# A change to a kernel

A Trainium2 kernel in raw Bass. Each change is traced through the code before it is run; then its result is given, and at the end why.

## The inputs

From the reference program:

~~~python
D_MODEL = 1024
BATCH = 1
SEQ = 256
DEPTH = 2
GRID_W = 64
CTX_LEN = 256
HEAD_DIM = 64
ATTN_WIDTH = D_MODEL // 2
N_Q_HEADS = ATTN_WIDTH // HEAD_DIM
N_KV_HEADS = N_Q_HEADS // 4
GQA_GROUP = N_Q_HEADS // N_KV_HEADS
KV_WIDTH = N_KV_HEADS * HEAD_DIM
POOL_WINDOWS = (2, 4, 8, 16)
N_POOL_GROUPS = len(POOL_WINDOWS)
POOL_WIDTH = D_MODEL // 4
POOL_GROUP = POOL_WIDTH // N_POOL_GROUPS
N_FOURIER_GROUPS = 4
FOURIER_WIDTH = D_MODEL // 4
FOURIER_GROUP = FOURIER_WIDTH // N_FOURIER_GROUPS
MIX_WIDTH = ATTN_WIDTH + POOL_WIDTH + FOURIER_WIDTH
Q_END = ATTN_WIDTH
K_END = Q_END + KV_WIDTH
KV_END = K_END + KV_WIDTH
POOL_END = KV_END + POOL_WIDTH
IN_WIDTH = POOL_END + FOURIER_WIDTH
D_FF = -(-8 * D_MODEL // (3 * 256)) * 256
Q_BLOCK = 128
ROPE_THETA = 10000.0
EPS = 1e-6
DEPTH_2 = 1
D_MIX = D_MODEL
D_ATT = D_MIX // 2
ATT_HEAD_DIM = 64
ATT_HEADS = D_ATT // ATT_HEAD_DIM
D_MLSTM = D_MIX - D_ATT
MLSTM_HEADS = 4
MLSTM_HEAD_DIM = D_MLSTM // MLSTM_HEADS
def setup_inputs(seed=0):
    out = dict(first_inputs(seed))
    for name, value in second_inputs(seed + 1).items():
        if name != "x":
            out[name + "_2"] = value
    return out
def setup_inputs(seed=0):
    import zlib
    import numpy as np
    out = dict(_drawn_inputs(seed))
    spreads = {}
    factors = {'b_ada': 2.732,
     'g_mix': 4.772,
     'g_ffn': 2.847,
     'q_gain': 8.0,
     'k_gain': 8.0,
     'pool_scale': 6.508,
     'b_ada_2': 3.596,
     'norm1_g_2': 8.0,
     'conv_b_2': 64.0,
     'attn_out_g_2': 8.0,
     'mlstm_out_g_2': 8.0,
     'norm2_g_2': 8.0,
     'b_rg_2': 8.0,
     'b_re_2': 34.337,
     'norm_f_g_2': 8.755}
    for name, (base, spread) in spreads.items():
        noise = np.random.default_rng([zlib.crc32(name.encode()), seed]).standard_normal(out[name].shape)
        drawn = base * np.exp(spread * noise) if base else spread * noise
        out[name] = jnp.asarray(drawn.astype(out[name].dtype))
    for name, factor in factors.items():
        out[name] = (out[name] * factor).astype(out[name].dtype)
    return out
~~~

## The kernel

This version passes the check below. Parts that the changes do not touch are left out, as marked.

~~~python
import numpy as np
import concourse.bass as bass
from concourse import mybir
F32 = mybir.dt.float32
F32R = mybir.dt.float32r
BF16 = mybir.dt.bfloat16
I32 = mybir.dt.int32
U32 = mybir.dt.uint32
ALU = mybir.AluOpType
ACT = mybir.ActivationFunctionType
AX = mybir.AxisListType
D = 1024
# ... lines 13 to 16 left out
N_EXP = 32
# ... lines 18 to 20 left out
N_BLOCKS = N_EXP + N_EXTRA
# ... lines 22 to 32 left out
def constants():
# ... lines 34 to 58 left out
    for w, win in enumerate(WINDOWS):
# ... lines 60 to 91 left out
KB = 1024
SCRATCH = 128
BASE = 128 + SCRATCH
SLOTS = 10
# ... lines 96 to 99 left out
class Load:
    def __init__(self, slot, landed, fill):
        self.slot, self.landed, self.fill, self.used, self.after = slot, landed, fill, None, None
class Ring:
    def __init__(self, n):
        self.n, self.i, self.held, self.counts, self.inside, self.loads = n, 0, set(), [0] * n, [None] * n, []
    def plan(self, fill, hold=False, parts=1):
# ... lines 107 to 113 left out
        load = Load(k, self.counts[k], fill)
        load.after, self.inside[k] = self.inside[k], load
        self.loads.append(load)
        return load
class Tile:
    def __init__(self, parts, n, N, pair=None):
        self.parts, self.n, self.N, self.out, self.pair, self.bank, self.after = parts, n, N, None, pair, None, None
def fm(ap, k):
    return ap.rearrange("p (k n) -> p k n", k=k)
def block_program(nc, A):
    def sem(name):
        return nc.alloc_semaphore(name)
    def at(name, shape, dt, off):
        return nc.alloc_sbuf_tensor_at(name, shape, dt, offset=BASE + off)
    oX, oH, oG, oR, oZ, oS, oW = 0, 16 * KB, 48 * KB, 92 * KB, 156 * KB, 176 * KB, 176 * KB + 9888
    o2 = oG + 16 * KB
# ... lines 130 to 132 left out
    GH = at("GH", [128, HALF, 512], F32R, oG)
    GL = at("GL", [128, HALF, 512], F32R, oG + 22 * KB)
    def slot_at(k):
        return oR + 8 * KB * k if k < 8 else oW + 22 * KB + 8 * KB * (k - 8)
    R = [at(f"R{i}", [128, 2048], F32, slot_at(i)) for i in range(SLOTS)]
    WH = [at(f"WH{i}", [128, HALF, 128], F32R, oW + i * 11264) for i in range(2)]
    WL = [at(f"WL{i}", [128, HALF, 128], F32R, oW + i * 11264 + 5632) for i in range(2)]
    QT = at("QT", [128, 4, 512], F32, oZ)
    KTr = at("KTr", [128, 512], F32, oZ + 8 * KB)
    Z = at("Z", [128, 4, 128], F32, oZ + 10 * KB)
    ZF = at("ZF", [128, 4, 2, 256], F32, oZ + 12 * KB)
    FW = at("FW", [128, 2, 256], F32, oG + 6 * KB)
    ZP = [at(f"ZP{j}", [128, 536], F32, oG + (16 + 25 * j) * KB) for j in range(2)]
    ZS = [at(f"ZS{j}", [128, 536], F32, oG + 32 * KB + 2144 * j) for j in range(2)]
    TMP = [at(f"TMP{i}", [128, 512], F32, oZ + 2 * KB * i) for i in range(8)]
# ... lines 148 to 156 left out
    VR = at("VR", [128, 3, 128], F32, oG)
    AT = at("AT", [128, 512], F32, oG + 20 * KB)
    ATF = at("ATF", [128, 512], F32, oZ + 16 * KB)
    ER = at("ER", [128, 3, 32], F32, oZ + 18 * KB)
    ZT = [at(f"ZT{i}", [128, 512], F32, oG + 2 * KB * i) for i in range(3)]
    HSQ = [at(f"HSQ{q}", [128, 512], F32, oG + 6 * KB + 2 * KB * q) for q in range(5)]
    RSQ = at("RSQ", [128, 512], F32, oG + 22 * KB)
    RSK = at("RSK", [32, 512], F32, oG + 24 * KB)
    HPK = at("HPK", [128, 128], F32, oG + 26 * KB)
    HPR = at("HPR", [128, 2], F32, oG + 26 * KB + 512)
    MU = [at(f"MU{i}", [128, 256], F32, oG + 38 * KB + KB * i) for i in range(3)]
    P1 = [at(f"P{i}", [128, 512], F32, o) for i, o in enumerate(
        (oH + 18 * KB, oH + 20 * KB, oH + 22 * KB, oH + 8 * KB, oH + 10 * KB, oH + 12 * KB))]
    PT = [at(f"PT{i}", [128, 4, 256], F32, oH + 24 * KB + 4 * KB * i) for i in range(2)]
    M2H = at("M2H", [128, 8, 256], F32R, oG)
    M2L = at("M2L", [128, 8, 256], F32R, oG + 8 * KB)
# ... lines 173 to 177 left out
    SEL = at("SEL", [4, 4, 128], F32, o2 + 25792)
    BC = at("BC", [128, 16], F32, o2 + 27840)
    S1 = at("S1", [4, 1], F32, o2 + 27904)
    POSI = at("POSI", [128, 256], I32, oZ + 11 * KB)
    QA = at("QA", [128, 4, 256], F32, oZ)
    KA = at("KA", [128, 4, 256], F32, oZ + 4 * KB)
    VA = at("VA", [128, 2, 512], F32, oZ + 8 * KB)
    VM = at("VM", [128, 2, 512], F32, oZ + 12 * KB)
    OM = at("OM", [128, 4, 256], F32, oZ + 16 * KB)
    ZU = [XT[:, 0, 256:512], at("ZU1", [128, 256], F32, oG + 2 * KB)[:, :]]
    RT2 = [at(f"RTA{j}", [128, 256], F32, oG + KB * j) for j in range(2)]
    P2 = [at(f"PB{j}", [128, 256], F32, oG + (4 + j) * KB) for j in range(4)]
    PT2 = [at(f"PTB{j}", [128, 2, 256], F32, oG + (8 + 2 * j) * KB) for j in range(2)]
    RSA = at("RSA", [128, 256], F32, oG + 7 * KB)
    SQ = [at(f"SQ{j}", [128, 512], F32, oG + (12 + 2 * j) * KB) for j in range(2)]
    WT = at("WT", [128, 4, 256], F32, oZ)
    SWt = at("SWt", [128, 4, 256], F32, oZ + 4 * KB)
    QW = at("QW", [128, 4, 128], F32, oZ + 8 * KB)
    KW = at("KW", [128, 4, 128], F32, oZ + 10 * KB)
    CN = at("CN", [128, 4, 129], F32, oG + 4 * KB)
    HN = at("HN", [128, 4, 2, 128], F32, oG + 12 * KB)
# ... lines 199 to 202 left out
    WRS = at("WRS", [128, 8, 36], F32, oZ + 17920)
    CBR = at("CBR", [128, 36], F32, oZ + 19072)
    TS = at("TS", [128, 36], F32, oZ + 19232)
    TW = at("TW", [128, 8, 36], F32, oZ + 11 * KB)
    JK5 = at("JK5", [128, 256], F32, oZ + 8 * KB)
    ROWS5 = at("ROWS5", [8, 256], F32, oZ + 9 * KB)
    MSK = at("MSK", [128, 2, 16, 8], F32, oZ + 13 * KB)
# ... lines 210 to 213 left out
    RT = at("RT", [128, 1700], F32, oZ)
    INTS = at("INTS", [128, 32], I32, oZ + 6912)
    WS4 = at("WS4", [128, N_BLOCKS], F32, oZ + 7168)
    PW = at("PW", [128, 4, 128], F32, oG + 14 * KB)
# ... lines 218 to 221 left out
    G8T = at("G8T", [8, 128], F32, oG + 8 * KB)
    G2Q = at("G2Q", [128, 256], F32, oG + 9 * KB)
    FG = at("FG", [128, 1024], F32, oZ + 16 * KB)
    NFB = at("NFB", [128, 1024], F32, oG + 10 * KB)
# ... lines 226 to 230 left out
    HT = [at(f"HT{i}", [128, 4, 32], F32, oH + 26 * KB + 512 * i) for i in range(2)]
# ... lines 232 to 237 left out
    PS = [nc.alloc_psum_tensor(f"ps{i}", [128, 512], F32) for i in range(8)]
# ... lines 239 to 243 left out
    d_ring = [sem(f"d_ring{k}") for k in range(SLOTS)]
    d_cs, d_two2, d_vec2 = sem("d_cs"), sem("d_two2"), sem("d_vec2")
    d_res, d_vec, d_wp, d_two, d_wr, d_out = (sem(n) for n in ("d_res", "d_vec", "d_wp", "d_two", "d_wr", "d_out"))
    s_init, s_vt, s_xt, s_x0, s_sc = (sem(n) for n in ("s_init", "s_vt", "s_xt", "s_x0", "s_sc"))
    s_amm, s_at, s_atr, s_mod = (sem(n) for n in ("s_amm", "s_at", "s_atr", "s_mod"))
    s_adv, s_er = sem("s_adv"), sem("s_er")
    s_sqa, s_sqd, s_sqh, s_sum, s_ln, s_rstd, s_sg, s_t, s_affa, s_affp, s_hh, s_hl = (
        sem(n) for n in ("s_sqa", "s_sqd", "s_sqh", "s_sum", "s_ln", "s_rstd", "s_sg", "s_t", "s_affa", "s_affp", "s_hh", "s_hl"))
    s_wh, s_wl, s_mm, s_xr = (sem(n) for n in ("s_wh", "s_wl", "s_mm", "s_xr"))
    s_evi, s_ztr, s_z, s_pads = (sem(n) for n in ("s_evi", "s_ztr", "s_z", "s_pads"))
    s_hsq, s_hnm, s_hln, s_hex, s_hnd, s_rp, s_rope = (
        sem(n) for n in ("s_hsq", "s_hnm", "s_hln", "s_hex", "s_hnd", "s_rp", "s_rope"))
    s_sco, s_max, s_ex, s_rcp, s_nrm, s_tn, s_pt, s_pv = (
        sem(n) for n in ("s_sco", "s_max", "s_ex", "s_rcp", "s_nrm", "s_tn", "s_pt", "s_pv"))
    s_gh, s_gl, s_mx, s_zf, s_fm, s_pm = (sem(n) for n in ("s_gh", "s_gl", "s_mx", "s_zf", "s_fm", "s_pm"))
    s_silu, s_gu, s_fh, s_fl = (sem(n) for n in ("s_silu", "s_gu", "s_fh", "s_fl"))
    s_tab, s_cs, s_cv, s_cvs, s_gt, s_ao, s_m2h, s_m2l, s_mla, s_mld, s_mlp = (
        sem(n) for n in ("s_tab", "s_cs", "s_cv", "s_cvs", "s_gt", "s_ao", "s_m2h", "s_m2l", "s_mla", "s_mld", "s_mlp"))
    s_rtp, s_rta, s_rtd, s_zero, s_close, s_g2, s_rs, d_nf = (
        sem(n) for n in ("s_rtp", "s_rta", "s_rtd", "s_zero", "s_close", "s_g2", "s_rs", "d_nf"))
    s_mc, s_mn, s_num, s_hq, s_hr, s_hf, s_mt = (sem(n) for n in ("s_mc", "s_mn", "s_num", "s_hq", "s_hr", "s_hf", "s_mt"))
    s_cnt, s_acc = sem("s_cnt"), sem("s_acc")
    s_fd, s_fp, s_fq, s_r5, s_root = (sem(n) for n in ("s_fd", "s_fp", "s_fq", "s_r5", "s_root"))
    s_cvt, s_warm, s_wd, s_gn = sem("s_cvt"), sem("s_warm"), sem("s_wd"), sem("s_gn")
    s_kq, s_hbc, s_hpk, s_fs = sem("s_kq"), sem("s_hbc"), sem("s_hpk"), sem("s_fs")
    s_ints, s_fsq, s_fr, s_fo, s_half = (sem(n) for n in ("s_ints", "s_fsq", "s_fr", "s_fo", "s_half"))
    ring = Ring(SLOTS)
    def token_load(name):
        return ring.plan(lambda e, k: e.dma_start(R[k][:, :].rearrange("p (a d) -> p a d", a=2),
                                                  A[name][0].rearrange("(a p) d -> p a d", p=128)).then_inc(d_ring[k], 16))
    def column_load(src, c0, n):
        v = src.rearrange("(k p) n -> p k n", p=128)
        return ring.plan(lambda e, k: e.dma_start(fm(R[k][:, 0:8 * n], 8), v[:, :, c0:c0 + n]).then_inc(d_ring[k], 16))
    def down_load(src, k0, kn, c0):
        v = src.rearrange("(k p) n -> p k n", p=128)
        return ring.plan(lambda e, k: e.dma_start(fm(R[k][:, 0:kn * 256], kn), v[:, k0:k0 + kn, c0:c0 + 256])
# ... lines 280 to 282 left out
    def out_load(src, c0):
        lo, hi = pair_rows(src)
        rest = src[512:1024].rearrange("(k p) n -> p k n", p=128)
        def fill(e, k):
            dst = fm(R[k][:, :], 8)
            e.dma_start(dst[0:64, 0:4, :], lo[:, :, c0:c0 + 256]).then_inc(d_ring[k], 16)
            e.dma_start(dst[64:128, 0:4, :], hi[:, :, c0:c0 + 256]).then_inc(d_ring[k], 16)
            e.dma_start(dst[:, 4:8, :], rest[:, :, c0:c0 + 256]).then_inc(d_ring[k], 16)
        return ring.plan(fill, parts=3)
    def const_load(name, n):
        return ring.plan(lambda e, k: e.dma_start(R[k][:, 0:n], A[name]).then_inc(d_ring[k], 16), hold=True)
    tiles, ada = [], []
    ada_src = [A["w_ada"][0], A["w_ada"][1], A["w_ada_2"][0]]
    def ada_load(src):
        return ring.plan(lambda e, k: e.dma_start(R[k][:, :], src).then_inc(d_ring[k], 16))
# ... lines 298 to 302 left out
    def plan_ada(n):
        for a in range(len(ada), len(ada) + n):
            load = ada_load(ada_rows(ON_PE[a // 8], a % 8))
            load.used = (s_amm, multiplied(a))
            ada.append(load)
# ... lines 308 to 310 left out
    def plan_weighed(b, n):
        for k in range(n[0], n[1]):
            if k == 0 and len(VECTORS_OF[b]) == 2:
                weighed_into[b] = ring.plan(None, hold=True, parts=0)
                weighed_into[b].used = (s_amm, summed_up(b))
            src = ada_rows(b, k)
            load = ring.plan(lambda e, k, src=src: e.dma_start(R[k][:, :], src).then_inc(d_ring[k], 16), hold=(k == 0))
            weighings[0] += len(VECTORS_OF[b])
            load.used = (s_adv, weighings[0]) if k else (s_amm, summed_up(b))
            weighed[b, k] = (load, weighings[0])
    def give_back(b):
        for load in (weighed[b, 0][0], weighed_into.get(b)):
            if load is not None:
                ring.held.discard(load.slot)
    def plan_tiles(src, cols, N, fill=0, each=8):
        for j, c in enumerate(cols):
# ... lines 327 to 330 left out
            tiles.append(Tile([(load, 128 * (c // 128 % 2), 8)], 128, N[j] if isinstance(N, list) else N))
            load.used = (s_wl, t + 1)
            plan_ada(fill)
    def plan_queries(src, j, N):
        v = src.rearrange("(k p) n -> p k n", p=128)[:, :, 0:512].rearrange("p k (h c) -> p k h c", h=2)
        def fill(e, k):
            dst = R[k][:, :].rearrange("p (k h n) -> p k h n", k=8, h=2)
            for g in range(2):
                e.dma_start(dst[:, :, g, :], v[:, :, g, 128 * j:128 * j + 128]).then_inc(d_ring[k], 16)
        load = ring.plan(fill, parts=2)
        for x in range(2):
            tiles.append(Tile([(load, 128 * x, 8)], 128, N, pair=x))
        load.used = (s_wl, len(tiles))
    tok = [token_load("x"), token_load("ctx")]
    for load in tok:
        load.used = (s_xt, 8)
    plan_ada(8)
    consts, first_of, MIXED = [], {}, (6, 10)
    for i in range(2):
# ... lines 350 to 357 left out
        consts.append(const_load("k_mix", K_END))
# ... lines 359 to 365 left out
        consts[i].used = (s_mx, MIXED[i])
        first_of["out", i] = len(tiles)
        for c in range(4):
            load = out_load(A["w_out"][i], 256 * c)
            for j in range(2):
                tiles.append(Tile([(load, 128 * j, 8)], 128, N))
            load.used = (s_wl, len(tiles))
        ring.held = set()
        for half in range(2):
            first_of["gu", i, half] = len(tiles)
            for c in range(0, 1408, 256):
# ... lines 377 to 379 left out
                for j in range(n // 128):
                    for load in (gate, up):
                        tiles.append(Tile([(load, 128 * j, 8)], 128, N))
                        load.used = (s_wl, len(tiles))
# ... lines 384 to 393 left out
            for c in range(4):
                pair = [(down_load(A["w_down"][i], HALF * half + k0, kn, 256 * c), kn) for k0, kn in ((0, 6), (6, 5))]
                for j in range(2):
                    tiles.append(Tile([(load, 128 * j, kn) for load, kn in pair], 128, N))
                    for load, _ in pair:
                        load.used = (s_wl, len(tiles))
# ... lines 400 to 406 left out
    third, fourth = (ring.plan(None, hold=True, parts=0) for _ in range(2))
    column_of = {"qa": 0, "ka": 512, "va": 1024, "q": 1536, "k": 2048, "v": 2560, "o": 3072}
    halves = {}
    for j, (name, m) in enumerate(pieces):
        if name == "g":
            load = column_load(A["w_in_2"][0], 3584, 8)
            tiles.append(Tile([(load, 0, 8)], 36, 256))
        else:
# ... lines 415 to 417 left out
            tiles.append(Tile([(load, 128 * (m % 2), 8)], 128, 256))
        load.used = (s_wl, len(tiles))
# ... lines 420 to 424 left out
    third.used = (s_mm, first_of["out2"])
    fourth.used = (s_mm, first_of["out2"] + 3)
    ring.held = set()
# ... lines 428 to 444 left out
    for j, (name, m) in enumerate(pieces):
# ... lines 446 to 454 left out
    ROWS2 = {j: q for q, j in enumerate(j for j, (name, m) in enumerate(pieces) if name in ("va", "v"))}
    last_in = {}
    for t, tile in enumerate(tiles):
# ... lines 458 to 460 left out
        tile.after = last_in.get(tile.bank)
# ... lines 462 to 486 left out
        for dst, src in first_rows[odd::2]:
# ... lines 488 to 490 left out
        for dst, src in other_rows:
# ... lines 492 to 524 left out
    def pe_start(e):
        e.wait_ge(d_res, 16)
        for k in range(KT):
# ... lines 528 to 532 left out
            if k == 0:
                e.wait_ge(d_ring[tok[0].slot], tok[0].landed)
                e.wait_ge(d_ring[tok[1].slot], tok[1].landed)
            if k >= 4:
                e.wait_ge(s_x0, k - 3)
            for a in range(4):
                last = e.transpose(PS[k % 4][:, 128 * a:128 * a + 128],
                                   R[tok[a // 2].slot][:, 1024 * (a % 2) + 128 * k:1024 * (a % 2) + 128 * k + 128], ident)
# ... lines 541 to 545 left out
    def sp_mixer_weights(e, layer):
        if layer:
            e.wait_ge(s_mx, MIXED[0])
        for k, name in enumerate(("w_pool", "w_four")):
# ... lines 550 to 552 left out
    def pe_ada(e, a):
        load, k = ada[a], a % 8
        e.wait_ge(d_ring[load.slot], load.landed)
# ... lines 556 to 559 left out
        for g in range(4):
            last = e.matmul(PS[6][32 * g:32 * g + 32, :], SC[:, k, :], R[load.slot][:, 512 * g:512 * g + 512], start=(k == 0),
                            stop=(k == 7))
        last.then_inc(s_amm, 1)
    def weighed_sums(b):
        return [R[(weighed[b, 0][0] if x == 0 else weighed_into[b]).slot] for x in range(len(VECTORS_OF[b]))]
    def dve_weigh(e, b, k):
        load, done = weighed[b, k]
        sums, vectors = weighed_sums(b), VECTORS_OF[b]
        e.wait_ge(d_ring[load.slot], load.landed)
        if k == 0:
            for x in reversed(range(len(vectors))):
                if x:
                    e.wait_ge(*weighed_into[b].after.used)
                elif len(vectors) == 2:
                    e.wait_ge(s_adv, done - 1)
                e.tensor_scalar(sums[x][:, :], R[load.slot][:, :], SC[:, 0, vectors[x]:vectors[x] + 1], None, ALU.mult).then_inc(s_adv, 1)
            return
        e.wait_ge(s_adv, done - len(vectors))
        for x, v in enumerate(vectors):
            e.scalar_tensor_tensor(sums[x][:, :], R[load.slot][:, :], SC[:, k, v:v + 1], sums[x][:, :], ALU.mult, ALU.add)\
# ... lines 581 to 587 left out
    def pe_weighed(e, b):
# ... lines 589 to 592 left out
        for x, v in enumerate(vectors):
# ... lines 594 to 626 left out
        which, c = b // 3, 16 * (b % 3)
# ... lines 628 to 674 left out
    def pool_sums(e, n, N):
        e.wait_ge(*square_done(n, 1))
        for a, k in enumerate((0, 2, 3, 4, 5)):
# ... lines 678 to 684 left out
    def pe_sum(e, n, N):
        for c, (count, value) in enumerate(((s_acc, 5 * n), square_done(n, 6))):
# ... lines 687 to 702 left out
    def act_rstd(e, n, N, w):
# ... lines 704 to 706 left out
        for s, part in enumerate(parts):
            e.wait_ge(s_sum, summed(n, s))
            e.activation(rb[:, part], PS[5 - s][:, 0:part.stop - part.start], ACT.Ln, bias=EB[:, 0:1], scale=1.0 / D).then_inc(s_ln, 1)
        for s, part in enumerate(parts):
# ... lines 711 to 794 left out
    IN_ROOMS = more_rooms("WI", oG + 22 * KB, oG + 30 * KB)
    GU_ROOMS = more_rooms("WG", oG + 14 * KB, oG + 36 * KB)
    IN2_ROOMS = more_rooms("WJ", oG + 8 * KB, oG + 16 * KB)
    fours = {first_of["in", 0]: IN_ROOMS, first_of["in", 1]: IN_ROOMS, first_of["gu", 0, 0]: GU_ROOMS,
             first_of["gu", 1, 0]: GU_ROOMS, first_of["in2"]: IN2_ROOMS}
    def held(tag, load):
        return [at(f"{tag}{x}", [128, 8, 128], F32R, slot_at(load.slot) + 4 * KB * y) for y, x in enumerate("HL")]
    OUT2_ROOMS = [held("WQ", fourth)] + [[at(f"WO{j}{x}", [128, 8, 128], F32R, oH + 8 * KB * j + 4 * KB * y)
                                          for y, x in enumerate("HL")] for j in range(4)]
# ... lines 804 to 828 left out
    def views(t, k0, load, col, K, room):
        tile = tiles[t]
        if tile.n == 36:
            return (R[load.slot][:, 0:64].rearrange("p (k h n) -> p k h n", k=8, h=2),
                    room[:, 0:8, 0:64].rearrange("p k (h n) -> p k h n", h=2)[:, :, :, 0:4])
        if tile.pair is None:
            ncol = load_cols(load, K)
            return fm(R[load.slot][:, 0:K * ncol], K)[:, :, col:col + tile.n], room[:, k0:k0 + K, 0:tile.n]
        return (R[load.slot][:, :].rearrange("p (k h n) -> p k h n", k=8, h=2)[:, :, :, 64 * tile.pair:64 * tile.pair + 64],
                room[:, 0:8, :].rearrange("p k (h n) -> p k h n", h=2))
    def dve_high(e, t):
        if t == t2 + 2:
            e.wait_ge(*fourth.after.used)
        if room[t][2]:
            e.wait_ge(s_mm, room[t][2])
        load, col, K = tiles[t].parts[0]
        e.wait_ge(d_ring[load.slot], load.landed)
        w, H = views(t, 0, load, col, K, room[t][0])
        e.tensor_copy(H, w).then_inc(s_wd, 1)
    def act_split(e, t):
        if t == first_third:
            e.wait_ge(*third.after.used)
# ... lines 851 to 853 left out
        for load, col, K in tiles[t].parts:
            e.wait_ge(d_ring[load.slot], load.landed)
# ... lines 856 to 862 left out
        for load, col, K in tiles[t].parts:
# ... lines 864 to 876 left out
    def pe_begin(e, t):
# ... lines 878 to 880 left out
        elif tile.after is not None:
            e.wait_ge(*tiles[tile.after].out)
# ... lines 883 to 913 left out
    def pe_four(e, t0, xh, xl, ready):
        for j in range(4):
            if t0 + j in bank_free:
                e.wait_ge(*bank_free[t0 + j])
            elif tiles[t0 + j].after is not None:
                e.wait_ge(*tiles[tiles[t0 + j].after].out)
# ... lines 920 to 933 left out
    def pe_linear(e, t0, n, xh, xl, ready, after=None, mid=None, begun=0):
        for j in range(n):
# ... lines 936 to 943 left out
            if after is not None:
                after(j)
    def linear(split, e, t0, n, after=None, begun=0, then=None):
# ... lines 947 to 949 left out
        for j in range(n):
# ... lines 951 to 962 left out
            if after is not None:
                after(j)
    def act_linear(e, t0, n, after=None, begun=0, then=None):
        linear(act_split, e, t0, n, after, begun, then)
    def dve_linear(e, t0, n, after=None, begun=0, then=None):
        linear(dve_split, e, t0, n, after, begun, then)
# ... lines 969 to 990 left out
        src = bank_of(t)[:, 0:N]
# ... lines 992 to 1013 left out
    def pe_four_weights(e, i):
        kc = R[consts[i].slot]
        e.wait_ge(d_ring[consts[i].slot], consts[i].landed)
# ... lines 1017 to 1019 left out
        for j in range(2):
            for x, c in enumerate((K_CD, K_SD)):
# ... lines 1022 to 1044 left out
    def pool_windows(e, i):
# ... lines 1046 to 1048 left out
        kc = R[consts[i].slot]
# ... lines 1050 to 1059 left out
        e.wait_ge(d_ring[consts[i].slot], consts[i].landed)
# ... lines 1061 to 1089 left out
        src, n = head_job(i, q)
# ... lines 1091 to 1131 left out
        src, n = head_job(i, q)
# ... lines 1133 to 1135 left out
    def pe_turn_keys(e, i):
        kc = R[consts[i].slot]
        e.wait_ge(d_ring[consts[i].slot], consts[i].landed)
        e.wait_ge(s_hnd, 5 * i + 1)
        e.matmul(PS[5][:, 0:256], kc[:, K_R1:K_R1 + 128], KTr[:, 0:256], start=True, stop=True).then_inc(s_rp, 1)
    def pe_turn_queries(e, i, h):
        kc = R[consts[i].slot]
# ... lines 1143 to 1295 left out
    def pe_values(e, A, m):
# ... lines 1297 to 1304 left out
        for j in range(nk):
            for g in range(2):
                mm = e.matmul(bank[64 * g:64 * g + 64, 0:256], Z[:, 2 * st + j, 64 * g:64 * g + 64], PT[g][:, j, :], start=(j == 0),
                              stop=(j == nk - 1))
                if j == nk - 1:
                    mm.then_inc(s_pv, 1)
# ... lines 1311 to 1339 left out
    def pe_mix(e, i, op):
        kc, o = R[consts[i].slot], MIX[i].index(op)
# ... lines 1342 to 1486 left out
    def pe_values2(e, m):
# ... lines 1488 to 1493 left out
        for lo, hi, n in ((0, 128, 1), (128, 256, 2)):
            for j in range(n):
                for g in range(2):
                    c = 128 * m + 64 * g
                    mm = e.matmul(PS[7][64 * g:64 * g + 64, lo:hi], VA[:, j, c:c + 64], PT2[g][:, j, lo:hi], start=(j == 0),
                                  stop=(j == n - 1))
                    if hi == 256 and j == 1:
                        mm.then_inc(s_pv, 1)
# ... lines 1502 to 1574 left out
    def pe_layer(e, i):
# ... lines 1576 to 1580 left out
        def sums(n, key):
            def after(j):
# ... lines 1583 to 1589 left out
            return after
# ... lines 1591 to 1662 left out
    def dve_layer(e, i):
# ... lines 1664 to 1674 left out
        def residual(key, gate, n=None):
# ... lines 1676 to 1679 left out
            def after(j):
# ... lines 1681 to 1687 left out
            return after
# ... lines 1689 to 1735 left out
    def dve_sine_part(e):
# ... lines 1737 to 1739 left out
        for q, (c, src) in enumerate(((c1, ang), (c2, rr), (c3, rr))):
# ... lines 1741 to 1763 left out
        src = bank_of(t)[:, 0:256]
# ... lines 1765 to 1806 left out
    def dve_gates(e):
        t = first_of["in2"] + 4
        e.wait_ge(s_mm, t + 1)
        for x, dst in enumerate((GI, GF)):
            e.tensor_scalar(dst[:, :], bank_of(t)[32 * x:32 * x + 4, 0:256], EB[0:4, 4 + x:5 + x], None, ALU.add).then_inc(s_gt, 1)
    def pe_rotary2(e, m):
# ... lines 1813 to 1820 left out
        for x, src in enumerate((QA, KA)):
            last = e.matmul(PS[3 + 3 * (m % 2)][:, 256 * x:256 * x + 256], TWO[:, B_R2:B_R2 + 128], src[:, m, :], start=True, stop=True)
        last.then_inc(s_rp, 1)
    def dve_rotary2(e, m):
        e.wait_ge(s_rp, 6 + m + 1)
        e.wait_ge(s_cs, 2)
        for x, src in enumerate((QA, KA)):
# ... lines 1828 to 2050 left out
    def pe_gate_columns(e):
        e.wait_ge(s_mla, 5)
        e.wait_ge(s_z, 10)
        for x, src in enumerate((bb, em)):
# ... lines 2055 to 2057 left out
    def pe_decay(e):
# ... lines 2059 to 2061 left out
        for h in range(4):
            mm = e.matmul(PS[4 + h // 2][:, 256 * (h % 2):256 * (h % 2) + 256], SEL[:, h, :], nm, start=True, stop=True)
            if h % 2:
                mm.then_inc(s_mlp, 1)
# ... lines 2066 to 2113 left out
    def pe_out2_first(e):
        def begin(j):
            e.wait_ge(*((s_mla, 11) if j == 3 else tiles[tiles[t2 + j].after].out))
# ... lines 2117 to 2181 left out
    def pe_raw_logits(e, ks):
# ... lines 2183 to 2185 left out
        if k == KT - 1:
            last.then_inc(s_rtp, 1)
# ... lines 2188 to 2213 left out
    def act_second(e):
# ... lines 2215 to 2227 left out
        def after(j):
# ... lines 2229 to 2233 left out
        act_linear(e, first_of["out2"], 8, after, begun=4)
        act_row_squares(e, 3)
    def dve_second(e):
# ... lines 2237 to 2255 left out
        def after(j):
# ... lines 2257 to 2263 left out
        dve_linear(e, first_of["out2"], 8, after, begun=4)
        dve_row_roots(e)
    used_columns = [0]
    def small(*shape):
        n = int(np.prod(shape))
        ap = RT[:, used_columns[0]:used_columns[0] + n]
        used_columns[0] += n
        if len(shape) == 2:
            ap = ap.rearrange("p (a b) -> p a b", a=shape[0])
        elif len(shape) == 3:
            ap = ap.rearrange("p (a b c) -> p a b c", a=shape[0], b=shape[1])
        return ap
    LG, G8, MX, MXE = small(2, 36), small(2, 8), small(2, 8), small(2, 8)
    IX, IXE = small(2, 8), small(2, 8)
    EG, GW, GIF, OG, EP, E8 = small(2, 4), small(2), small(2), small(2, 4), small(2, 32), small(2, 8)
    R1, RD, WGT, IDF = small(2), small(2), small(2, 2), small(2, 2)
    AA, A01, PR = small(4, 32), small(2, 32), small(4, 32)
    PP, S0, S1b, BIG, GS, BLK, POS = (small(4) for _ in range(7))
    IND, XI, TX, BS, EIA = small(32), small(32), small(32), small(2, 32), small(32)
    GSB, PM = small(6, 4), small(N_BLOCKS)
    TJ = at("TJ", [128, 2, N_EXTRA, 32], F32, oG + 10 * KB)
    iota = TWO[:, B_IOTA:B_IOTA + 256]
    bmod = TWO[:, B_MOD:B_MOD + 128]
    w_src = (A["w1_2"][0], A["w3_2"][0], A["w2_2"][0])
    class Experts:
        def __init__(self, tag, base, n, rooms):
            self.base, self.n, self.rooms = base, n, rooms
            names = ("slot", "gath", "xg", "used", "u", "tu", "si", "h", "y", "st1", "st", "gb")
            (self.slot, self.gath, self.xg, self.used, self.u, self.tu, self.si, self.h, self.y, self.st1, self.st, self.gb) = (
                sem(f"s_{tag}_{name}") for name in names)
    LOADS = 6
    def expert_view(b, j):
        src = w_src[(0, 1, 0, 1, 2, 2)[j]]
        if j < 4:
            return src[b].rearrange("(p k) n -> p k n", k=8)[:, 4 * (j // 2):4 * (j // 2) + 4, :], 4
        return src[b][256 * (j - 4):256 * (j - 4) + 256].rearrange("(p k) n -> p k n", k=2), 2
    X0 = Experts("e", 0, N_EXP, [])
    MORE = ((o2 + 8320, (s_mld, 24)), *((oS + 6816 + 8 * KB * q, (s_mm, t2 + 2)) for q in range(3)), (oH + 8 * KB, (s_mm, t2 + 5)),
            (oG, (s_mm, N_TILES)), (oX, (s_rtp, 1)), (oX + 8 * KB, (s_rtp, 1)), (oZ + 8 * KB, (s_r5, 3)))
    ONCE = 4
    d_more = [sem(f"d_more{q}") for q in range(len(MORE))]
    R += [at(f"R{SLOTS + q}", [128, 2048], F32, off) for q, (off, _) in enumerate(MORE)]
    latest = {}
    for q in range(len(MORE)):
        latest[SLOTS + q] = Load(SLOTS + q, 0, None)
        latest[SLOTS + q].used = MORE[q][1]
    order = [(b, j) for b in range(N_EXP - 2) for j in range(LOADS)]
    order += [(N_EXP - 2 + x, j) for js in (range(4), range(4, 6)) for x in range(2) for j in js]
    def more_load(l, k):
        src, kn = expert_view(*order[l])
        landed_at = d_ring[k] if k < SLOTS else d_more[k - SLOTS]
        load = Load(k, latest[k].landed + 16, lambda e, k: e.dma_start(fm(R[k][:, :], kn), src).then_inc(landed_at, 16))
        load.after, latest[k] = latest[k], load
# ... lines 2317 to 2322 stand in the diff
    places = by_split[:4] + [third.slot, by_split[4], SLOTS, by_split[5]] + list(range(SLOTS + 1, SLOTS + ONCE)) + [fourth.slot]
# ... lines 2324 to 2332 stand in the diff
    class Count:
        def __init__(self, n):
            self.n = n
        def up(self):
            self.n += 1
            return 1
    at_step = {}
    SLOTS_MADE = 4
    RANKS, TOTALS = PS[7][:, 0:64], PS[6][:, 0:32]
    def pool_router(e):
        e.wait_ge(s_m2l, 8)
        e.memset(ZERO[:, :], 0.0).then_inc(s_zero, 1)
    def sp_final_gain(e):
        e.wait_ge(s_rtp, SLOTS_MADE)
        e.dma_start(FG[0:1, :], A["norm_f_g_2"].unsqueeze(0)).then_inc(d_nf, 16)
    def act_router(e):
        e.wait_ge(s_r5, 3)
        e.activation(RS5, RS5, ACT.Sqrt).then_inc(s_root, 1)
        e.wait_ge(s_root, 1)
        for g in range(4):
            for a in range(2):
                e.activation(H2T[:, a, :].rearrange("t (k p) -> t p k", k=8)[:, 32 * g:32 * g + 32, :],
                             PS[g][:, 256 * a:256 * a + 256].rearrange("t (p k) -> t p k", k=8), ACT.Copy, scale=RS5[:, a:a + 1])\
                    .then_inc(s_rta, 1)
        e.wait_ge(s_rtp, 2)
        e.activation(G8T[:, :], PS[5][0:8, 0:128], ACT.Copy).then_inc(s_g2, 1)
        e.wait_ge(s_rtd, at_step["eg"])
        e.activation(EG, EG, ACT.Exp).then_inc(s_rta, 1)
        e.wait_ge(s_rtd, at_step["r1"])
        e.activation(R1, R1, ACT.Exp).then_inc(s_rta, 1)
    def pe_stay_warm(e, n):
        for _ in range(n):
            e.matmul(PS[4][:, 0:256], ident, iota, start=True, stop=True)
    def pe_router(e):
        e.wait_ge(s_fd, 6)
        pe_stay_warm(e, 4)
        e.wait_ge(s_rtd, at_step["logits"])
        e.transpose(PS[5][0:8, 0:128], MOD[:, 2, 40:48, V2], ident).then_inc(s_rtp, 1)
        pe_stay_warm(e, 7)
        pe_counts(e)
    def pe_second_gates(e):
        e.wait_ge(s_g2, 1)
        e.wait_ge(s_rtd, at_step["pp"])
        for j in range(2):
            last = e.matmul(PS[6][:, 128 * j:128 * j + 128], TWO[0:8, B_PICK + 128 * j:B_PICK + 128 * j + 128], G8T[:, :],
                            start=True, stop=True)
        last.then_inc(s_rtp, 1)
    def act_second_gates(e):
        e.wait_ge(s_rtp, 3)
        e.activation(G2Q[:, :], PS[6][:, 0:256], ACT.Copy).then_inc(s_g2, 1)
    def pe_counts(e):
# ... lines 2384 to 2389 left out
    def pe_slots(e):
# ... lines 2391 to 2397 left out
        last.then_inc(s_rtp, 1)
    def dve_router(e):
# ... lines 2400 to 2407 left out
        e.wait_ge(s_rtp, 1)
# ... lines 2409 to 2465 left out
        e.scalar_tensor_tensor(BS[:, 1, :], XI, float(N_EXP - 1), iota[:, 0:32], ALU.add, ALU.subtract).then_inc(s_rtd, c.up())
# ... lines 2467 to 2499 left out
        e.wait_ge(s_rtp, 4)
# ... lines 2501 to 2533 left out
        S, g, cols = SLOT[B % 2], X.base // BATCH + B, slice(c0, c1)
# ... lines 2535 to 2555 left out
        for a in range(2):
            last = e.matmul(gather_bank(B, k)[:, 0:256], H2T[:, a, 128 * k:128 * k + 128], SLOT[B % 2][:, a, :], start=(a == 0),
                            stop=(a == 1))
        last.then_inc(X.gath, 1)
    def act_gather(e, X, B, k):
        e.wait_ge(X.gath, less(X, 8 * B + k) + 1)
        if B >= 2:
            e.wait_ge(X.used, LOADS * (8 * (B - 2) + 7) + 4)
        elif X is X0:
            e.wait_ge(X.used, 2 * LOADS)
        act_scaled(e, B, k, slice(0, 256), gather_bank(B, k)[:, 0:256]).then_inc(X.xg, 1)
    def pe_first_gather(e):
        e.wait_ge(s_rta, 8)
        e.wait_ge(X0.slot, 2)
        for k in range(KT):
            if k == 4:
                e.wait_ge(s_g2, 1)
            for a in range(2):
                last = e.matmul(PS[4 + k // 4][:, FIRST * (k % 4):FIRST * (k % 4) + FIRST], H2T[:, a, 128 * k:128 * k + 128], SLOT[0][:, a, 0:FIRST],
                                start=(a == 0), stop=(a == 1))
            if k % 4 == 3:
                last.then_inc(X0.gath, 1)
    def act_scaled(e, B, k, cols, src):
        return e.activation(XG[B % 2][:, k, cols], src, ACT.Identity, bias=SGX[:, 1, k:k + 1], scale=SGX[:, 0, k:k + 1])
    def act_first_gather(e):
        e.wait_ge(s_fd, 7)
        for k in range(KT):
            if k % 4 == 0:
                e.wait_ge(X0.gath, k // 4 + 1)
            last = act_scaled(e, 0, k, slice(0, FIRST), PS[4 + k // 4][:, FIRST * (k % 4):FIRST * (k % 4) + FIRST])
            if k % 4 == 3:
                last.then_inc(X0.xg, 1)
    def pe_rest_gather(e, p):
        n = 256 - FIRST
        e.wait_ge(X0.slot, 6)
        e.wait_ge(X0.xg, 2 + p)
        e.wait_ge(s_g2, 2)
        for x in range(2):
            k = 2 * p + x
            for a in range(2):
                last = e.matmul(PS[7][:, n * x:n * x + n], H2T[:, a, 128 * k:128 * k + 128], SLOT[0][:, a, FIRST:256], start=(a == 0),
                                stop=(a == 1))
        last.then_inc(X0.gath, 1)
    def act_rest_gather(e, p):
        n = 256 - FIRST
        e.wait_ge(X0.gath, 3 + p)
        for x in range(2):
            last = act_scaled(e, 0, 2 * p + x, slice(FIRST, 256), PS[7][:, n * x:n * x + n])
        last.then_inc(X0.xg, 1)
    def step_of(X, b, j):
        return order.index((b, j)) if X is X0 else LOADS * b + j
# ... lines 2607 to 2613 stand in the diff
        if b:
            e.wait_ge(X.u, b)
        x = XG[b // BATCH % 2][:, :, CAP * (b % BATCH):CAP * (b % BATCH) + CAP]
# ... lines 2617 to 2626 stand in the diff
    def act_gate_up(e, X, b):
        e.wait_ge(X.used, step_of(X, b, 3) + 1)
        if b >= 2:
            e.wait_ge(X.tu, b - 1)
        e.activation(U[b % 2][:, :].rearrange("p (k m) -> p m k", k=2), PS[4][:, 0:256].rearrange("p (m k) -> p m k", k=2), ACT.Copy)\
            .then_inc(X.u, 1)
    def pe_turned(e, X, b):
        e.wait_ge(X.u, b + 1)
        if b:
            e.wait_ge(X.h, b)
        elif X is X0:
            e.wait_ge(s_rtd, at_step["end"])
        for q in range(2):
            last = e.transpose(PS[5][:, 128 * q:128 * q + 128], U[b % 2][:, 128 * q:128 * q + 128], ident)
        last.then_inc(X.tu, 1)
    def turned_part(which):
        return PS[5][:, 0:256].rearrange("p (c w h s) -> p c w h s", c=2, w=2, h=2)[:, :, which, :, :]
    def by_chunk(ap):
        return ap.rearrange("p (h c) s -> p c h s", c=2)
    def act_hidden(e, X, b):
        e.wait_ge(X.tu, b + 1)
        if b:
            e.wait_ge(X.h, b)
        e.activation(by_chunk(SIL[:, :, :]), turned_part(0), ACT.Silu).then_inc(X.si, 1)
    def dve_hidden(e, X, b):
        e.wait_ge(X.si, b + 1)
        if b >= 2:
            e.wait_ge(X.used, LOADS * (b - 1))
        e.tensor_tensor(by_chunk(HT[b % 2][:, :, :]), turned_part(1), by_chunk(SIL[:, :, :]), ALU.mult).then_inc(X.h, 1)
    def pe_down(e, X, b):
        e.wait_ge(X.h, b + 1)
# ... lines 2658 to 2667 stand in the diff
        e.wait_ge(X.used, step_of(X, b, 5) + 1)
        if b >= 2:
            e.wait_ge(X.gb, b - 1)
        e.scalar_tensor_tensor(Y[b % 2][:, :], PS[6][:, 0:256], WS4[:, X.base + b:X.base + b + 1], G2Q[:, :], ALU.mult, ALU.mult)\
            .then_inc(X.y, 1)
    def dve_places(e, X, b):
        T, p = SB_T[b % 3], PM[:, X.base + b:X.base + b + 1]
        if b >= 3:
            e.wait_ge(X.gb, b - 2)
        e.tensor_scalar(T[:, :], GSR[:, 0, :], p, None, ALU.is_equal).then_inc(X.st1, 1)
        e.wait_ge(X.st1, b + 1)
        e.scalar_tensor_tensor(T[:, :], GSR[:, 1, :], p, T[:, :], ALU.is_equal, ALU.add).then_inc(X.st, 1)
    def pe_back(e, X, b):
        if b < 0:
            return
        e.wait_ge(X.y, b + 1)
        e.wait_ge(X.st, b + 1)
        for a in range(2):
            for g in range(4):
                r = slice(32 * g, 32 * g + 32)
                last = e.matmul(PS[g][:, 256 * a:256 * a + 256], SB_T[b % 3][r, 128 * a:128 * a + 128], Y[b % 2][r, :], start=False,
                                stop=False, skip_group_check=True)
        last.then_inc(X.gb, 1)
    def batches(X):
        return -(-X.n // BATCH)
    def gathers(X, b):
        if X is X0 and b < BATCH:
            return [(1, k) for k in ((), (), (0, 1), (2, 3), (4,), (5,), (6,), (7,))[b]]
        return [(b // BATCH + 1, b % BATCH)] if b // BATCH + 1 < batches(X) else []
    LAST = N_EXP - 1
    GAIN_IN = (26, 27)
    def pe_final_gain(e, h):
        e.wait_ge(d_nf, 16)
        if h:
            e.wait_ge(s_g2, 2 + h)
        e.matmul(PS[7][:, :], ONES[0:1, :], FG[0:1, 512 * h:512 * h + 512], start=True, stop=True).then_inc(s_gn, 1)
    def act_final_gain(e, h):
        e.wait_ge(s_gn, h + 1)
        e.activation(NFB[:, 512 * h:512 * h + 512], PS[7][:, :], ACT.Copy).then_inc(s_g2, 1)
    def pe_experts(e, X, stop):
        if X is X0:
            pe_first_gather(e)
        else:
            for k in range(8):
                pe_gather(e, X, 0, k)
        for b in range(stop):
            pe_gate_up(e, X, b)
            if X is X0 and b == 0:
                pe_second_gates(e)
                pe_slots(e)
            if X is X0 and b < 2:
# ... lines 2719 to 2776 left out
    def sp_extras(e):
        regs = {}
        for l in range(LOADS * N_EXTRA):
            b, j = l // LOADS, l % LOADS
            if l >= SLOTS:
                e.wait_ge(X1.used, l - SLOTS + 1)
            if j == 0:
                regs[b] = (e.value_load(INTS[0:1, b:b + 1], min_val=0, max_val=N_EXP - 1),
# ... lines 2785 to 2787 left out
            if j < 4:
                v, kn = src.rearrange("a (p k) n -> p (a k) n", k=8)[:, 4 * (j // 2):4 * (j // 2) + 4, :], 4
            else:
                v, kn = src[:, 256 * (j - 4):256 * (j - 4) + 256, :].rearrange("a (p k) n -> p (a k) n", k=2), 2
            e.dma_start(fm(R[l % SLOTS][:, :], kn), v, cond=on).then_inc(d_ring[l % SLOTS], 16)
        for k in range(SLOTS):
            e.wait_ge(d_ring[k], latest[k].landed + 16 * len(range(k, LOADS * N_EXTRA, SLOTS)))
# ... lines 2795 to 2811 left out
    def pe_crowded(e):
        pe_last(e)
        pe_back(e, X0, LAST)
        e.wait_ge(X0.gb, N_EXP)
# ... lines 2816 to 2820 left out
    def act_alone(e):
        act_last(e)
        act_final(e, X0, N_EXP)
    def act_crowded(e):
        act_last(e)
        e.wait_ge(X0.gb, N_EXP)
# ... lines 2827 to 2837 left out
    def dve_crowded(e):
        dve_last(e)
        e.wait_ge(X0.gb, N_EXP)
# ... lines 2841 to 2846 left out
    def sp_crowded(e):
        e.wait_ge(X0.gb, N_EXP)
# ... lines 2849 to 2883 left out
    with nc.Block() as block:
# ... lines 2885 to 2909 left out
        def _(e):
            pe_start(e)
            for k in range(KT):
                pe_first_sum(e, k)
            for a in range(8):
                pe_ada(e, a)
            pe_ada_turn(e, 0)
            pe_layer(e, 0)
            pe_layer(e, 1)
            pe_second(e)
            pe_router(e)
            pe_experts(e, X0, LAST - 1)
            where_crowded(e, pe_alone, pe_crowded)
        @block.gpsimd
        def _(e):
            pool_first_norm(e, lambda k: MOD[:, 0, k, 1:2])
            pool_windows(e, 0)
            pool_sum_columns(e)
            pool_sums(e, 1, 512)
            pool_sums(e, 2, 512)
            pool_windows(e, 1)
            pool_sums(e, 3, 256)
            pool_sums(e, 4, 256)
            pool_squares_a(e)
            pool_router(e)
        @block.sync
        def _(e):
            for load in tok:
                load.fill(e, load.slot)
            load_vectors(e, 1)
            for load in ring.loads[2:]:
                if load is ring.loads[12]:
                    sp_other_vectors(e)
                elif load is ring.loads[16]:
                    sp_rotary_table(e)
                    sp_mixer_weights(e, 0)
                elif load is tiles[first_of["gu", 0, 0] + 10].parts[0][0]:
                    sp_mixer_weights(e, 1)
                elif load is tiles[first_of["gu", 1, 0] + 10].parts[0][0]:
                    sp_positions(e)
                elif load is tiles[first_of["in2"] + 5].parts[0][0]:
                    sp_router_weights(e)
                elif load is gain_follows:
                    sp_final_gain(e)
                if load.fill is not None and load.after is not None:
                    e.wait_ge(*load.after.used)
                if load.fill is not None:
                    load.fill(e, load.slot)
            where_crowded(e, sp_alone, sp_crowded)
            e.wait_ge(d_nf, 16)
            for k in range(SLOTS):
                e.wait_ge(d_ring[k], latest[k].landed)
            for q in range(len(MORE)):
                e.wait_ge(d_more[q], latest[SLOTS + q].landed)
            e.wait_ge(d_res, 16)
            e.wait_ge(d_cs, 16)
            e.wait_ge(d_vec, N_VEC)
            e.wait_ge(d_vec2, N_MORE)
            e.wait_ge(d_wp, 256)
            e.wait_ge(d_two, 64)
            e.wait_ge(d_two2, 16)
            e.wait_ge(d_wr, 64)
_INS = ("x", "c", "ctx", "c_ctx", "w_ada", "b_ada", "g_mix", "g_ffn", "w_in", "q_gain", "k_gain", "w_pool",
        "pool_scale", "w_four", "w_out", "w_gate_up", "w_down", "c_2", "positions_2", "w_ada_2", "b_ada_2",
        "norm1_g_2", "w_in_2", "b_gate_2", "conv_w_2", "conv_b_2", "attn_out_g_2", "mlstm_out_g_2", "w_out_2",
        "norm2_g_2", "w_rg_2", "b_rg_2", "w_re_2", "b_re_2", "w1_2", "w3_2", "w2_2", "norm_f_g_2")
_OUTS = [((1, 256, 1024), "float32")]
def kernel(**inputs):
    import numpy as _np
    import concourse.bacc as _bacc
    from concourse import mybir as _mybir
    from concourse.bass_utils import run_bass_kernel_spmd as _run
    nc = _bacc.Bacc("TRN2", target_bir_lowering=False, num_devices=1, dynamic_dma_scratch_size=SCRATCH)
    arrays, args = {}, {}
    for name, a in [(n, inputs[n]) for n in _INS] + sorted(constants().items()):
        a = _np.ascontiguousarray(a)
        arrays[f"in_{name}_dram"] = a
        args[name] = nc.dram_tensor(f"in_{name}_dram", a.shape, _mybir.dt.from_np(a.dtype), kind="ExternalInput").ap()
    shape, dtype = _OUTS[0]
    args["out"] = nc.dram_tensor("out_0_dram", shape, _mybir.dt.from_np(_np.dtype(dtype)), kind="ExternalOutput").ap()
    block_program(nc, args)
    r = _run(nc, [arrays], core_ids=[0])
    return r.results[0]["out_0_dram"]
~~~

## The check

Each version is built for the chip and then run in the instruction-level simulator with its race detector on. The run must end, and the outputs must be finite and agree with the reference within bounds. A version can fail by a data race, a semaphore race, a deadlock, NaN or inf, wrong values, a read of memory that it has not written, or a refusal by the build. The simulator fills memory that was never written with NaN and refuses most reads of bytes that still belong to an earlier tile. The race detector takes semaphore waits and drains, with what follows from them, as order. Queue order serves between TensorE's matmuls and transposes, except in the row-tile case below; on another engine it does not order a compute instruction's write after an earlier compute instruction's read, whatever the distance. It also counts as data races, when nothing orders them, two engines on one PSUM bank and 32-partition quadrant, reads included; two matmuls from different row tiles of one tiling mode into one bank and quadrant; and two Pool instructions in which different Q7 cores both read or both write the same 16 partitions, the cores being counted from each operand's start partition. A wait on an engine's compute instruction covers its earlier compute instructions. Most reads of SBUF or PSUM bytes last written under another tensor's name are refused, padding included.

## Change 1, to the kernel above

~~~diff
--- before.py
+++ after.py
@@ -2317,6 +2317,21 @@
         load.used = (X0.used, l + 1)
         ring.loads.append(load)
         X0.rooms.append((k, landed_at, load.landed))
+    d_halves = sem("d_halves")
+    HALVES = [at(f"RH{x}", [128, 2, 512], F32, off) for x, off in enumerate((oG + 10 * KB, oZ + 16 * KB))]
+    def halves_load(l):
+        b, j = order[l]
+        src, kn = expert_view(b, j)
+        read_by = Load(SLOTS + len(MORE), 0, None)
+        read_by.used = (s_rtp, 1)
+        def fill(e, k):
+            for x in range(2):
+                e.dma_start(HALVES[x][:, :, :], src[:, 2 * x:2 * x + 2, :]).then_inc(d_halves, 16)
+        load = Load(SLOTS + len(MORE), 32, fill)
+        load.after, load.used = read_by, (X0.used, l + 1)
+        ring.loads.append(load)
+        X0.rooms.append((None, d_halves, 32))
+        return l
     for k in range(SLOTS):
         latest[k] = ring.inside[k]
     by_split = sorted((k for k in range(SLOTS) if k not in (third.slot, fourth.slot)), key=lambda k: latest[k].used[1])
@@ -2324,9 +2339,10 @@
     places += by_split[6:] + list(range(SLOTS + ONCE, SLOTS + len(MORE)))
     for l, k in enumerate(places):
         more_load(l, k)
+    in_halves = halves_load(len(places))
     turn = [k for k in places if k != SLOTS + ONCE]
-    for l in range(len(places), LOADS * N_EXP):
-        more_load(l, turn[(l - len(places)) % len(turn)])
+    for l in range(in_halves + 1, LOADS * N_EXP):
+        more_load(l, turn[(l - in_halves - 1) % len(turn)])
     gain_follows = ring.loads[-LOADS * (N_EXP - 8)]
     X1 = Experts("x", N_EXP, N_EXTRA, [(l % SLOTS, d_ring[l % SLOTS], latest[l % SLOTS].landed + 16 * (l // SLOTS + 1))
                                        for l in range(LOADS * N_EXTRA)])
@@ -2607,7 +2623,10 @@
     def landed(e, X, b, j):
         slot, count, value = X.rooms[step_of(X, b, j)]
         e.wait_ge(count, value)
-        return R[slot]
+        if slot is None:
+            return lambda k: HALVES[k // 2][:, k % 2, :]
+        w = fm(R[slot][:, :], 4 if j < 4 else 2)
+        return lambda k: w[:, k, :]
     def pe_gate_up(e, X, b):
         first = X is X0 and b == 0
         e.wait_ge(X.xg, 1 if first else 2 if X is X0 and b < 2 else less(X, 8 * (b // BATCH) + 8))
@@ -2617,10 +2636,10 @@
         for hf in range(2):
             if first and hf:
                 e.wait_ge(X.xg, 2)
-            w = [fm(landed(e, X, b, 2 * hf)[:, :], 4), fm(landed(e, X, b, 2 * hf + 1)[:, :], 4)]
+            w = [landed(e, X, b, 2 * hf), landed(e, X, b, 2 * hf + 1)]
             for k in range(4):
                 for g in range(4):
-                    mm = e.matmul(PS[4][32 * g:32 * g + 32, 0:256], x[:, 4 * hf + k, :], w[g // 2][:, k, 256 * (g % 2):256 * (g % 2) + 256],
+                    mm = e.matmul(PS[4][32 * g:32 * g + 32, 0:256], x[:, 4 * hf + k, :], w[g // 2](k)[:, 256 * (g % 2):256 * (g % 2) + 256],
                                   start=(hf == 0 and k == 0), stop=(hf == 1 and k == 3))
                     if k == 3 and g % 2:
                         mm.then_inc(X.used, 1)
@@ -2658,10 +2677,10 @@
         if b:
             e.wait_ge(X.y, b)
         for hf in range(2):
-            w = fm(landed(e, X, b, 4 + hf)[:, :], 2)
+            w = landed(e, X, b, 4 + hf)
             for k in range(2):
                 for g in range(4):
-                    mm = e.matmul(PS[6][32 * g:32 * g + 32, 0:256], HT[b % 2][:, 2 * hf + k, :], w[:, k, 256 * g:256 * g + 256],
+                    mm = e.matmul(PS[6][32 * g:32 * g + 32, 0:256], HT[b % 2][:, 2 * hf + k, :], w(k)[:, 256 * g:256 * g + 256],
                                   start=(hf == 0 and k == 0), stop=(hf == 1 and k == 1))
             mm.then_inc(X.used, 1)
     def dve_down(e, X, b):
~~~

### Trace

1. The diff, hunk by hunk.
 - Hunk 1 adds semaphore `d_halves`, two tensors `RH0` at oG + 10 KB and `RH1` at oZ + 16 KB, each `[128, 2, 512]` F32, and `halves_load`.
 - Hunk 2 calls `halves_load(len(places))` and shifts every later load by one in `turn`.
 - Hunk 3 makes `landed` return a function of k.
 - Hunks 4 and 5 feed that function to the gate/up matmuls into `PS[4]` and the down matmuls into `PS[6]`.

2. Which load goes there? `by_split` has SLOTS - 2 = 8 entries, cut as 4 + 1 + 1 + the rest (2). With `third.slot`, `fourth.slot` and the nine MORE rooms, `places` has 19 entries. So l = 19, and `order[19]` is (3, 1), as 19 = 6*3 + 1. With j = 1, `expert_view` gives `w3` with k from 0 to 3, `[128, 4, 512]`. The fill copies `src[:, 0:2, :]` and `src[:, 2:4, :]`, both `[128, 2, 512]`, the same shape as the destinations. Each side is 4 KB per partition: RH0 covers oG + 10240..14336, and RH1 covers oZ + 16384..20480, which ends exactly at oS = 176 KB. The shapes and bounds hold.

3. Does the index function read the right half? For k = 0..3, `HALVES[k // 2][:, k % 2, :]` gives RH0 row 0, RH0 row 1, RH1 row 0 and RH1 row 1. Those are source k 0, 1, 2 and 3. The slice `256 * (g % 2)` follows for g = 2, 3, which are the ones that take `w[1]`. In the ordinary case `w[:, k, :]` is the old operand, and `w` is local to each call, so the closures do not share it. For the down part kn is 2 and k is 0..1. The operands stay F32 in SBUF for TensorE, as before.

4. Can the wait on `d_halves` be met early? Two DMAs add 16 each and the wait is for 32, the sum of both. No other increments exist, so the intermediate mix described in the Trainium skill's page on DMA, where a partial count says nothing, does not arise. The end of the sync program has no wait on it, but PE waits for it before reading. That closes on `X0.rooms.append((None, d_halves, 32))`.

5. Do the shifted loads keep their accounting? `turn` drops slot 14 and has 18 entries. Load 20 takes `turn[0]`, with `after` = load 0 and wait `X0.used >= 1`. Load 37 takes `turn[17]`, whose earlier load is 18, so it waits for 19. Load 38 takes `turn[0]` again and waits for 21. The last, l = 191, has 171 % 18 = 9 and follows load 173 with `used >= 174`. `X0.rooms` is appended in order of l. The total of expert loads stays 192, so `gain_follows` is still load 48. `X1.rooms` and `sp_extras` read `latest`, which follows the new distribution. No cycle appears: load 19 waits only on `s_rtp >= 1`, which earlier MORE loads at oX also wait on.

6. Is the late reuse of the rooms safe? FG shares oZ + 16 KB with RH1. `sp_final_gain` is issued before load 48's wait but after load 47's. Load 47 is `turn[9]`, whose previous load is 29, so it waited for `X0.used >= 30`. RH1 is read at step 19, counted at 20. The FG DMA therefore follows the last read of RH1. NFB at oG + 10 KB is written by ACT only after `s_gn`, from a PE matmul placed by `GAIN_IN = (26, 27)`, well after expert 3 on the PE queue. That direction is ordered.

7. The other direction: what lives in these bytes when load 19 is issued? Its gate is `read_by.used = (s_rtp, 1)`. SP has also passed the waits of loads 0..18, of which the latest visible are `(s_mm, N_TILES)`, `(s_rtp, 1)` and `(s_r5, 3)`. `s_rtp` reaches 1 from `pe_raw_logits` at k = KT - 1: the raw logits are in PSUM. `s_r5 >= 3` is what `act_router` waits for before its Sqrt of `RS5`. So load 19 may run before the router has formed its logits.

8. RH1 against the router's constants. oZ + 16384..20480 holds
 - `WRS` at 17920, 8*36*4 = 1152 bytes, ending at 19072;
 - `CBR` at 19072, 144 bytes, ending at 19216;
 - `TS` at 19232, 144 bytes, ending at 19376.
 WRS looks like the PE logits operand, and if so its reads end at `s_rtp` 1. CBR is a `[128, 36]` tile, as wide as one `LG` row. The raw product has to be scaled by `RS5` before a bias is added, and `dve_router` does its logits work after `e.wait_ge(s_rtp, 1)`. The lines that read CBR (2409 onward) are left out, so the read is inferred, but its place would be after the very count that releases the DMA. DVE and SP then both start from `s_rtp >= 1` and nothing orders them.

9. RH0 against TJ. `TJ = at("TJ", [128, 2, N_EXTRA, 32], F32, oG + 10 * KB)` starts at the same byte as RH0. It is declared with the router's scratch, beside `BS`, `EIA` and `PM`, and its shape, extras by 32 experts, suits the choice of extra blocks. That work must follow the ranks and totals of `pe_counts`, which come after the logits, thus after `s_rtp` 1. If that choice is made in `dve_router`, DVE would write and read TJ while the SP DMA lands expert 3's weights, or after it, in which case the weights are lost before PE reads them. TJ's accesses are also in left-out lines. Only a count late in the router would separate them, if those lines are in `dve_router`.

10. Is there visible evidence of what count the room needs? `sp_final_gain`, the old DMA into oZ + 16 KB, has `e.wait_ge(s_rtp, SLOTS_MADE)` with `SLOTS_MADE = 4`. The new DMA into the same bytes on all partitions asks for 1. The increments 2 (G8T transpose, after `at_step["logits"]`), 3 (second gates, after `at_step["pp"]`) and 4 (slots) are what carry DVE progress. Count 1 carries none of the router's. The earlier wait on `s_r5` does not supply it either, since the root feeds the logits.

11. Could a slow SP hide it? Loads 0..18 are gated by earlier work, and load 19 comes straight after load 18, without any `X0.used` wait before it. A DMA's timing is no order for the race detector. Nothing on the SP queue before load 19 waits on `s_rtd`, `s_rta` or `X0.slot`.

12. Weighing. Indices, counts, slot rotation and the later FG/NFB reuse all close. The open place is the first fill of RH0 and RH1 at `s_rtp >= 1`, over CBR and TJ, which the router most likely uses after that count. The forecast is a data race between the SP DMA and the Vector accesses. It ranks above corrupted logits or a refused read of bytes under another name, since those are consequences of the same missing order. The reservation is that the exact CBR and TJ lines are not printed.

Verdict before the run: it fails with a data race (chance of passing: 10 in 100).

### Result

The version failed with a data race.

~~~text
RaceCondition: Single-core race (core 0)
WRITE(RH1_240) without proper synchronization with prior op READ(CBR_158) which is DVE instruction #1038, but this WRITE is only synchronized with DVE instructions through #1036. The current op is SDMA packets on HWDGE queue of SP (qSPDynamicHW) engines 0,1,2,3,4,5,6,7,8,9,10,11,12,13,14,15 (#274 on engine 0).
Prior Instruction I-2277 : DVE TensorScalarPtr out=[dt.float32@RT_167_set+36:[[1700, 128], [1, 36]]] in=[dt.float32@ps7_set:[[512, 128], [1, 36]], dt.float32@ST_91_set+41:[[48, 128], [1, 1]], dt.float32@CBR_158_set:[[36, 128], [1, 36]]] op0=AluOpType.mult reverse0=False op1=AluOpType.add reverse1=False apply_transpose=False is_tensor_scalar_addr=False is_scalar_tensor_tensor=True is_tensor_tensor_scan=False negate_second_output=False  update:S[s_rtd]++1
Current Instruction I-16604 :  SP DMACopy out=[dt.float32@RH1_240_set:[[1024, 128], [1, 1024]]] in=[dt.float32@in_w3_2_dram_set+1573888:[[4096, 128], [1, 1024]]] queue=qSPDynamicHW mode=Copy oob_is_err=True cce_op=AluOpType.bypass single_packet=False ant_dge_precooked=True  update:S[d_halves]+=16
~~~

## Trying a fix

Step 8 found it: load 19's write of `RH1_240`, released by `(s_rtp, 1)`, is ordered through DVE #1036, while #1038 reads `CBR_158`. `RH1` needs a count behind the router's Vector read of `CBR`, and `RH0` may need one too; `(X0.h, 1)` follows `dve_router` and needs no load past expert 0.

~~~diff
--- before.py
+++ after.py
@@ -2324,5 +2324,5 @@
         src, kn = expert_view(b, j)
         read_by = Load(SLOTS + len(MORE), 0, None)
-        read_by.used = (s_rtp, 1)
+        read_by.used = (X0.h, 1)
         def fill(e, k):
             for x in range(2):
~~~

`dve_hidden` for expert 0 likely follows all of `dve_router` on the Vector queue, and its chain through `X.si` and `X.tu` covers `act_gate_up`, `pe_turned` and `at_step["end"]`. Loads 0 to 18 are issued first and feed expert 0, so no cycle should appear. What remains is a left-out use of either room after expert 0's hidden step, or a PE order that needs load 19 sooner; both look unlikely. Chance of passing: 86 in 100.

The patched version passed the check.

The run confirms that `(X0.h, 1)` removes the reported race and builds no deadlock; the patched version was not run on a chip. It adds more order than the `CBR` read needs and gives up overlap: load 19, and every load queued behind it on SP, waits for expert 0's hidden step. "Loads 0 to 18 are issued first and feed expert 0" is false: only loads 0 to 5 do. The need at `RH0` and the place of `dve_router` were guesses at left-out lines.

## Why change 1 failed

The rule that decides the case is that DVE and the DMAs that SP issues are ordered only through semaphores, which the Trainium skill's architecture overview states for the engines. A count from which the reader itself starts orders nothing after the reader.

Before the change, the printed DMA into the bytes of `RH1` was that for `FG`, on one partition, held behind `e.wait_ge(s_rtp, SLOTS_MADE)`, a count of 4.

A chip has the same hazard: if the weights land first, the bias is wrong. How often the timing would allow that was not run.

The trace in hindsight. Steps 7, 8 and 10 decided it: the gate at 1, `CBR` inside `RH1`, and later `s_rtp` counts as the ones that carry the router's DVE progress. The message confirms the read that step 8 inferred from left-out lines.

Step 9 stays open. The failing run named only the `CBR` pair, so it does not show whether `TJ` in `RH0` raced. Its "Only a count late in the router would separate them" rests on unprinted accesses.

The recounted sums hold: 19 places, load 19 as (3, 1), `turn` of 18, load 191 after 173, `gain_follows` at load 48.

To carry over. When a DMA is given a new room over old scratch that engines other than the issuing one use, list every tensor in its bytes and require a wait that comes, directly or through other waits, after those engines' last read or write of each that is to come before the DMA; a count that the reader itself starts from does not order the DMA after it.
